# A change to a kernel

A Trainium2 kernel in Tile. Each change is traced through the code before it is run; then its result is given, and at the end why.

## The inputs

From the reference program:

~~~python
D_MODEL = 1024
BATCH = 1
SEQ = 1024
DEPTH = 1
DEC_BATCH = 8
DEC_SEQ = 4
PAST_LEN = 2048
PAGE_SIZE = 128
HEAD_DIM = 64
N_HEADS_ATTN = 8
N_HEADS_RWKV = 8
C_ATTN = N_HEADS_ATTN * HEAD_DIM
C_RWKV = N_HEADS_RWKV * HEAD_DIM
DILATIONS = ((128, 1), (512, 4), (2048, 16))
MAX_WINDOW = 2048
N_BUCKETS = 32
MAX_DISTANCE = 2048
LORA_DECAY = 32
LORA_ICLR = 32
LORA_GATE = 64
COLS_RWKV = 3 * C_RWKV + LORA_DECAY + LORA_ICLR + LORA_GATE
D_IN = 3 * C_ATTN + COLS_RWKV
PEER_HEADS = 8
PEER_KEYS = 128
PEER_EXPERTS = PEER_KEYS * PEER_KEYS
PEER_QDIM = 256
PEER_HALF = PEER_QDIM // 2
PEER_TOPK = 16
PEER_CHUNK = 256
NORM_EPS = 1e-6
GN_EPS = 64e-5
NEG_INF = -1e30
ATTN_SCALE = HEAD_DIM ** -0.5
kernel_name = 'hymba_dilated_rwkv7_peer_step'
~~~

The reference program's inputs, by name, type and shape:

~~~text
x_prompt: float32 [1, 1024, 1024]
x_sample: float32 [8, 4, 1024]
c_prompt: float32 [1, 1024]
c_sample: float32 [8, 1024]
cache_k_win: float32 [1, 8, 2048, 8, 64]
cache_v_win: float32 [1, 8, 2048, 8, 64]
state_wkv: float32 [1, 8, 8, 64, 64]
state_shift: float32 [1, 8, 1664]
ada_w: float32 [1, 1024, 6144]
ada_b: float32 [1, 6144]
norm1_g: float32 [1, 1024]
norm2_g: float32 [1, 1024]
w_in: float32 [1, 1024, 3200]
q_norm_g: float32 [1, 64]
k_norm_g: float32 [1, 64]
rel_bias: float32 [32, 8]
mu_shift: float32 [1, 1664]
w0: float32 [1, 512]
w_w2: float32 [1, 32, 512]
a0: float32 [1, 512]
w_a2: float32 [1, 32, 512]
w_g2: float32 [1, 64, 512]
k_k: float32 [1, 512]
k_a: float32 [1, 512]
r_k: float32 [1, 8, 64]
lnx_g: float32 [1, 512]
lnx_b: float32 [1, 512]
w_out: float32 [1, 1024, 1024]
w_peer_q: float32 [1, 1024, 2048]
peer_sub_keys: float32 [1, 8, 2, 128, 128]
expert_u: float32 [1, 16384, 1024]
expert_v: float32 [1, 16384, 1024]
~~~

## The kernel

This version passes the check below. Parts that the changes do not touch are left out, as marked.

~~~python
import itertools
import math
from contextlib import ExitStack
import numpy as np
import concourse.bass as bass
import concourse.tile as tile
from concourse import mybir
from concourse._compat import with_exitstack
FT = mybir.dt.float32
FR = mybir.dt.float32r
I32 = mybir.dt.int32
U32 = mybir.dt.uint32
AF = mybir.ActivationFunctionType
OP = mybir.AluOpType
AX = mybir.AxisListType
D = 1024
T = 1024
NS = 32
N = T + NS
NT = T // 128
KD = D // 128
H = 8
C = 64
# ... lines 24 to 28 left out
TOPK = 16
BIG = -1.0e30
FAR = 384
NEAR = 512
NKEY = FAR + NEAR
NKS = NKEY + NS
RECTS = ((0, 1, 16), (1, 1, 8), (2, 1, 5), (3, 1, 4), (4, 1, 3), (5, 3, 2), (8, 8, 1))
NROW = 5
NW = 3
NCV = 3
AHEAD = 3000
POOL_LO = (1, 2, 3, 4, 5, 6, 7, 8, 9)
EARLY = 1
NCAND = sum(a * b for _, a, b in RECTS)
def _bucket(d):
    d = np.asarray(d, dtype=np.int64)
    safe = np.maximum(d, 1) / 16
    large = 16 + (np.log(safe) / math.log(2048 / 16) * 16).astype(np.int64)
    return np.where(d < 16, d, np.minimum(large, 31))
def _mult(d):
    d = np.asarray(d)
    m = ((d >= 0) & (d <= 128)).astype(np.int64)
    m += (d >= 0) & (d <= 512) & (d % 4 == 0)
    m += (d >= 0) & (d <= 2048) & (d % 16 == 0)
    return m
def _shape_constants():
    f = np.float32
    i = np.arange(128)
    out = {}
    out["ident"] = np.eye(128, dtype=f)
    out["flip"] = np.eye(128, dtype=f)[::-1]
    same64 = (i[:, None] // 64) == (i[None, :] // 64)
    strict = (same64 & (i[:, None] < i[None, :])).astype(f)
    incl = (same64 & (i[:, None] <= i[None, :])).astype(f)
    out["mask_a"] = strict
    out["mask_r"] = incl
    same32 = (i[:, None] // 32) == (i[None, :] // 32)
    out["mask_o"] = (same64 & ~same32 & (i[:, None] < i[None, :])).astype(f)
    out["mask_bd"] = same64.astype(f)
    s4 = (i[:, None] // 4) == (i[None, :] // 4)
    out["bsel"] = np.stack([((2 * p + i[:, None] // 64) == np.arange(8)[None, :]) for p in range(4)], 1).reshape(128, 32).astype(f)
    out["hm"] = np.repeat((((i[:, None] // 4) % 8) == np.arange(8)[None, :])[:, :, None], 1, 2).reshape(128, 8).astype(f)
    out["halves"] = np.stack([i < 64, i >= 64], 1).astype(f)
    out["place"] = np.repeat(16384 * np.arange(NCAND, dtype=f)[None], 128, 0)
    out["tok"] = (128 * np.arange(8)[None] + i[:, None]).astype(f)
    out["qsel"] = np.tile(np.eye(32, dtype=f), (4, 1))
    d = 1023 - np.arange(1152)
    m = _mult(d)
    b = _bucket(np.maximum(d, 0))
    tab = np.zeros((33, 1152), f)
    tab[:32] = (b[None] == np.arange(32)[:, None]) & (m[None] > 0)
    tab[32] = np.where(m > 0, np.log(np.maximum(m, 1)), BIG)
    out["btab"] = tab
    pos = np.concatenate([(16 * np.arange(FAR // 4)[:, None] + np.arange(4)[None]).ravel(),
                          np.arange(2048 - NEAR, 2048)])
    oh = np.zeros((4, 32, NKS), f)
    lm = np.full((2, 4, 4, NKS), BIG, f)
    for s in range(4):
# ... lines 87 to 89 left out
        oh[s, :, :NKEY] = (bb[None] == np.arange(32)[:, None]) & (m[None] > 0)
        lm[:, :, s, :NKEY] = np.where(m > 0, np.log(np.maximum(m, 1)), BIG)
        for b in range(8):
            for s2 in range(4):
                d = s - s2
                if d >= 0:
                    oh[s, _bucket(d), NKEY + 4 * b + s2] = 1.0
                    lm[b // 4, b % 4, s, NKEY + 4 * b + s2] = math.log(float(_mult(d)))
# ... lines 98 to 108 left out
def _ap(t, offset, ap):
    return bass.AP(tensor=t.tensor, offset=t.offset + offset, ap=ap)
class _Meter:
    def __init__(self):
        self.e = dict.fromkeys(("ve", "sc", "gp", "te", "dma"), 0.0)
# ... lines 114 to 120 left out
    def add(self, eng, op, out, args):
# ... lines 122 to 124 left out
        if "dma" in op:
            gathered = op.startswith("indirect")
            if gathered:
                self.e["gp"] += 1040.0
# ... lines 129 to 133 left out
        if eng == "te":
            cost = n * 0.425 + 8 if args.dtype == FR else n * 1.67 + 5
# ... lines 136 to 156 left out
        self.meter, self.name, self.engine = meter, name, engine
# ... lines 158 to 165 left out
def tile_hybrid_step(ctx, tc, ins, outs):
    nc = tc.nc
    A = ins
    meter = _Meter()
    ve, sc, gp, te, sy = (_Metered(meter, n, e) for n, e in (("ve", nc.vector), ("sc", nc.scalar), ("gp", nc.gpsimd),
                                                               ("te", nc.tensor), ("sy", nc.sync)))
    def open_pool(es, name, side="left"):
        return es.enter_context(tc.tile_pool(name=name, bufs=1, side=side, reuse_waits="tile"))
    def open_psum(es, name, side="left", **tags):
        pool = es.enter_context(tc.tile_pool(name=name, bufs=1, space=bass.MemoryType.PSUM, side=side, reuse_waits="tile"))
# ... lines 176 to 179 left out
    dram = ctx.enter_context(tc.tile_pool(name="dram", bufs=1, space=bass.MemoryType.DRAM))
    def load(pool, name, shape=None, src=None):
        src = A["c_" + name] if src is None else src
        t = pool.tile(list(shape or src.shape), FT, name="c_" + name)
        sy.dma_start(t, src)
        return t
    def split(src, hi, lo, eng=None):
        sc.copy(hi, src)
        (eng or ve).tensor_tensor(lo, src, hi.bitcast(FT), op=OP.subtract)
    def piece(pool, src, kn, eng, bufs, wbufs):
        w = pool.tile([128, 1024], FT, tag="w", name="w", bufs=wbufs).rearrange("p (k c) -> p k c", k=kn)
        sy.dma_start(w, src)
# ... lines 192 to 194 left out
    def mm3(out, l, r, first, last):
        if len(l) == 1:
            te.matmul(out, l[0], r[0], start=first, stop=last)
            return
        te.matmul(out, l[0], r[0], start=first, stop=False)
        te.matmul(out, l[0], r[1], start=False, stop=False)
        te.matmul(out, l[1], r[0], start=False, stop=last)
    ident = load(const, "ident")
    def rsqrt(pool, x, scale, bias, shape, name, floor=None):
# ... lines 204 to 206 left out
        if floor is None:
            ve.tensor_scalar(v, x, scale, bias, op0=OP.mult, op1=OP.add)
# ... lines 209 to 212 left out
        ve.tensor_tensor(z, y, y, op=OP.mult)
        ve.scalar_tensor_tensor(z, v, -0.5, z, op0=OP.mult, op1=OP.mult)
        ve.scalar_tensor_tensor(y, z, 1.5, y, op0=OP.add, op1=OP.mult)
        return y
    par = load(const, "par", src=A["par"])
# ... lines 218 to 241 left out
    mod_d = dram.tile([9, 6 * D], FT, name="mod_d")
    qkv_d = [dram.tile([NT + 1, 128, WA], FT, name=f"{x}_d") for x in "qkv"]
    pb_d = dram.tile([NCR, 128, N + 1], FT, name="pb_d")
    mix_d = dram.tile([KD, 128, N], FT, name="mix_d")
    x1_d = dram.tile([NT + 1, 128, D], FT, name="x1_d")
    h2_d = dram.tile([NT + 1, 128, D], FT, name="h2_d")
    wq_d = dram.tile([8, 128, KD, 256], FT, name="wq_d")
    bias_d = dram.tile([H, 1152], FT, name="bias_d")
    skew_d = dram.tile([H, 128, T], FT, name="skew_d")
    eids, gates = {}, {}
    def open_picked(es, name, tiles, ring=None):
        pa = open_pool(es, name)
        eid, gate = (_Ring(lambda i, x=x, dt=dt: pa.tile([128, 128], dt, tag=x, name=f"{x}{i}", bufs=ring or len(tiles)))
                     for x, dt in (("eid", I32), ("gate", FT)))
        for i in tiles:
            eids[i], gates[i] = eid, gate
# ... lines 258 to 261 left out
    def mod_rows(pool, seg, i, tag, n, bufs=1):
        t = pool.tile([128, D], FT, tag=tag, name=tag, bufs=bufs)
        o = seg * D
        if i < NT:
            sy.dma_start(t, _ap(mod_d, o, [[0, 128], [1, D]]))
        else:
            for b in range(8):
                sy.dma_start(t[4 * b:4 * b + 4, :], _ap(mod_d, (1 + b) * 6 * D + o, [[0, 4], [1, D]]))
# ... lines 270 to 275 left out
    mask_bd = load(const, "mask_bd")
    def conditioning(pa):
        cT = load(pa, "cT", src=A["cT"])
        scT = pa.tile([128, KD, 32], FT, name="scT")
        gp.memset(scT, 0.0)
        sc.activation(scT[:, :, :9], cT, AF.Silu)
        return scT
    def ada_rows(pa, pp, scT, r, bufs):
        ps = pp("ada")
        for k in range(KD):
            for g in range(4):
                if g % 2 == 0:
                    w = pa.tile([128, 1024], FT, tag="adaw", name="adaw", bufs=bufs)
                    c0 = (4 * r + g) * 512
                    (sy if r else gp).dma_start(w, A["ada_w"][k * 128:(k + 1) * 128, c0:c0 + 1024])
# ... lines 291 to 294 left out
        bias = pa.tile([128, 512], FT, tag="adab", name="adab", bufs=2)
        for g in range(4):
            c0 = (4 * r + g) * 512
            sy.dma_start(bias[32 * g:32 * g + 32, :], _ap(A["ada_b"], c0, [[0, 32], [1, 512]]))
        md = pa.tile([128, 512], FT, tag="md", name="md", bufs=2)
        ve.tensor_tensor(md, ps, bias, op=OP.add)
        if r == 2:
            n2 = pa.tile([128, 512], FT, tag="adab", name="n2", bufs=2)
            for g in range(2):
                sy.dma_start(n2[32 * g:32 * g + 32, :], _ap(A["norm2_g"], 512 * g, [[0, 32], [1, 512]]))
            ve.scalar_tensor_tensor(md[:64], md[:64], 1.0, n2[:64], op0=OP.add, op1=OP.mult)
        for g in range(4):
            c0 = (4 * r + g) * 512
            sy.dma_start(mod_d[:, c0:c0 + 512], md[32 * g:32 * g + 9, :])
        pt = pp("ada")
        for j in range(4):
            te.transpose(pt[:, j * 128:(j + 1) * 128], md[:, j * 128:(j + 1) * 128], ident)
        v = pt.rearrange("p (j g b) -> p g j b", j=4, g=4)
        for g in range(2):
            ks = slice(4 * g, 4 * g + 4)
            if r == 0:
                sc.copy(ab1[:, 1, ks, :], v[:, g, :, :9])
                ve.scalar_tensor_tensor(ab1[:, 0, ks, :], v[:, 2 + g, :, :9], 1.0,
                                        P("n1", 4 * g, 4)[:, :, None].to_broadcast([128, 4, 9]),
                                        op0=OP.add, op1=OP.mult)
            else:
                sc.copy(ab2[:, 2 - r, ks, :], v[:, 4 - 2 * r + g, :, :9])
    def scaled(out, pt, k, ab=ab1):
        sc.activation(out, pt, AF.Identity, scale=ab[:, 0, k, 0:1], bias=ab[:, 1, k, 0:1])
    def scaled_sample(out, pt, ab):
        ve.tensor_tensor(out, pt.rearrange("p (k b s) -> p k b s", k=KD, b=8),
                         ab[:, 0, :, 1:, None].to_broadcast([128, KD, 8, 4]), op=OP.mult)
        ve.tensor_tensor(out, out, ab[:, 1, :, 1:, None].to_broadcast([128, KD, 8, 4]), op=OP.add)
    def norm_rows(pa, tiles):
# ... lines 329 to 331 left out
        for j, i in enumerate(tiles):
            sy.dma_start(x[:rows(i), j], A["x"][NS + 128 * i:NS + 128 * i + 128, :] if i < NT else A["x"][:NS, :])
        ve.memset(ss, 1.0)
        for j, i in enumerate(tiles):
            n = rows(i)
            junk = pa.tile([128, D], FT, tag="junk", name="junk", bufs=1)
            sc.activation(junk[:n], x[:n, j], AF.Square, accum_out=ss[:n, j:j + 1])
        rstd = rsqrt(pa, ss, 1.0 / D, 1e-6, [128, nt], "rstd")
        for j, i in enumerate(tiles):
            n = rows(i)
            sc.activation(x[:n, j], x[:n, j], AF.Identity, scale=rstd[:n, j:j + 1])
        return x
    def norm_in(pa, pp, tiles, put):
        x = norm_rows(pa, tiles)
        yield
        m = [j for j, i in enumerate(tiles) if i < NT]
        if tiles[0] == NT:
            pt = pp("tr")
            for k in range(KD):
                te.transpose(pt[:, k * 32:(k + 1) * 32], x[:NS, 0, k * 128:(k + 1) * 128], ident[:NS, :NS])
            hs = pa.tile([128, KD, 8, 4], FT, name="hs")
            scaled_sample(hs, pt[:, :256], ab1)
            put(slice(0, KD), slice(0, NS), hs.rearrange("p k b s -> p k (b s)"))
            yield
        c0 = NS if tiles[0] == NT else 0
        for k in range(KD):
            pt = pp("tr")
            for y, j in enumerate(m):
                te.transpose(pt[:, y * 128:(y + 1) * 128], x[:, j, k * 128:(k + 1) * 128], ident)
            n = 128 * len(m)
            hf = pa.tile([128, 512], FT, tag="hf", name="hf", bufs=2)
            scaled(hf[:, :n], pt[:, :n], k)
            put(k, slice(c0, c0 + n), hf[:, :n])
            yield
    def project(pw, pp, hT, tiles, bufs=3, wbufs=2, rbufs=1, engs=(gp,)):
        kg = pw.tile([128, C], FT, name="kg")
        sy.dma_start(kg, _ap(A["k_norm_g"], 0, [[0, 128], [1, C]]))
# ... lines 369 to 374 left out
        def w_in(c0, k0, kn):
            return piece(pw, _ap(A["w_in"], k0 * 128 * DIN + c0, [[DIN, 128], [128 * DIN, kn], [1, 1024 // kn]]), kn, next(lows), bufs, wbufs)
# ... lines 377 to 436 left out
    R = {}
# ... lines 438 to 450 left out
        R["S"] = [rc.tile([128, 4, 128], FT, name=f"S{i}") for i in range(2)]
# ... lines 452 to 465 left out
        ps = pp("rw")
# ... lines 467 to 473 left out
        ps = pp("rw")
# ... lines 475 to 479 left out
    def spread(pool, pp, rn, p, n, nj):
# ... lines 481 to 484 left out
        pn = pp("rw")
# ... lines 486 to 500 left out
        pt = pp("rw")
# ... lines 502 to 506 left out
        ve.tensor_tensor(o, o, bv, op=OP.add)
        ve.tensor_tensor(o, o, g, op=OP.mult)
# ... lines 509 to 511 left out
    def rwkv_prompt(pp, side, qs):
        n = 256
        both = (0, 1)
        for qi in qs:
            t0 = 256 * qi
            with ExitStack() as es:
# ... lines 518 to 520 left out
                with ExitStack() as e2:
# ... lines 522 to 546 left out
                    def prepare(gq):
# ... lines 548 to 579 left out
                        for u, p in enumerate(pr):
                            pn = spread(pt_, pp, rn, p, n, 2)
# ... lines 582 to 607 left out
                with ExitStack() as e3:
# ... lines 609 to 629 left out
                    tv = pm.tile([128, 16, 32], FT, name="tv")
# ... lines 631 to 760 left out
                after = ()
                for j in range(2):
# ... lines 763 to 765 left out
                    after = ((norm_out(j, ych, py), True),)
# ... lines 767 to 807 left out
    def attn_prompt(pp, side, tiles, nb=None, pa=None, wide=False):
        with ExitStack() as es:
# ... lines 810 to 836 left out
            def scores(p, j, h):
                vr, kT, qm, bt = live[p]
                nk = 128 * (tiles[j] + 1)
# ... lines 840 to 844 left out
                for c in range(npc):
# ... lines 846 to 849 left out
                    ve.tensor_tensor_reduce(out=st[:, k0:k1], in0=ps[:, :k1 - k0], in1=bt[:, h, b0:b0 + k1 - k0],
                                            scale=-1.0, scalar=3.0e38 if c == 0 else mx[:, 0:1],
                                            op0=OP.add, op1=OP.min, accum_out=mx[:, c:c + 1])
                sc.activation(st[:, :nk], st[:, :nk], AF.Exp, scale=-1.0, bias=mx[:, npc - 1:npc],
                              accum_out=live[p, j][:, h:h + 1])
                live[p, j, h] = st
            def values(p, j, h):
# ... lines 857 to 904 left out
    def attn_sample(pp, side, pa=None):
# ... lines 906 to 1027 left out
    def rwkv_sample(pp, side):
        n = NS
        with ExitStack() as es:
# ... lines 1031 to 1056 left out
            for p in range(4):
                psl = slice(p * 128, (p + 1) * 128)
                xk, r, v_ = xs[:, 4 + p], xs[:, p], xs[:, 8 + p]
                pn = spread(pm, pp, rn, p, n, 1)
# ... lines 1061 to 1081 left out
                for j, x in enumerate((kk, kka, k2, r)):
                    te.transpose(pt[:n, j * 128:(j + 1) * 128], x, ident)
                tok = pm.tile([NS, 2, 5, C], FT, tag="tok", name="tok", bufs=1)
                sc.copy(tok[:, :, :4], pt[:n].rearrange("p (a j c) -> p j a c", a=4, j=2))
                pt = pp("rw")
                te.transpose(pt[:n, :128], v_, ident)
                sc.copy(tok[:, :, 4], pt[:n, :128].rearrange("p (j c) -> p j c", j=2))
                for j in range(2):
                    sy.dma_start(_ap(samp_d, (2 * p + j) * SX + C, [[H * SX, 8], [6 * C, 4], [1, 5 * C]]),
                                 tok[:, j].rearrange("t x c -> t (x c)"))
# ... lines 1092 to 1098 left out
            for e in range(2):
                ps_ = slice(64 * e, 64 * e + 64)
                sy.dma_start(vec[ps_].rearrange("p t x c -> p t (x c)"), _ap(samp_d, 0, [[SX, 64], [6 * C, 4], [1, 5 * C]]))
                sy.dma_start(vv[ps_], _ap(samp_d, 5 * C + 32 * e, [[SX, 64], [6 * C, 4], [1, 32]]))
# ... lines 1103 to 1107 left out
            bc = lambda a, t: vec[:, t, a, None, :].to_broadcast(full)
            for t in range(4):
                ve.tensor_tensor(t1, st, bc(1, t), op=OP.mult)
                ve.tensor_reduce(sa, t1, axis=AX.X, op=OP.add, negate=True)
                gp.tensor_tensor(st, st, bc(0, t), op=OP.mult)
                yield
                gp.tensor_tensor(t1, sa[:, :, None].to_broadcast(full), bc(2, t), op=OP.mult)
                gp.tensor_tensor(st, st, t1, op=OP.add)
                yield
                gp.tensor_tensor(t1, vv[:, t, :, None].to_broadcast(full), bc(3, t), op=OP.mult)
                gp.tensor_tensor(st, st, t1, op=OP.add)
                yield
                ve.tensor_tensor(t1, st, bc(4, t), op=OP.mult)
                ve.tensor_reduce(yv[:, t], t1, axis=AX.X, op=OP.add)
                yield
            sy.dma_start(outs["wkv_s"], st.rearrange("p a b -> p (a b)"))
            for e in range(2):
                sy.dma_start(_ap(ys_d, 32 * e, [[4 * C, 64], [C, 4], [1, 32]]), yv[64 * e:64 * e + 64])
            y = pm.tile([128, WA], FT, tag="vec", name="yts", bufs=1)
            for b in range(8):
                sy.dma_start(y[4 * b:4 * b + 4].rearrange("s (h c) -> s h c", h=H),
                             _ap(ys_d, b * H * 4 * C, [[C, 4], [4 * C, H], [1, C]]))
            group_norm(pm, pp, y, NS, bv, g, 0)
            yield
    def weights(pa, src, bufs=NW):
        for k in range(0, KD, 2):
            w = pa.tile([128, 2, 256], FT, tag="w", name="w", bufs=bufs)
            sy.dma_start(w, src(k))
            for j in range(2):
                yield k + j, w[:, j]
    def shared_banks(pp, tiles):
        bk = [pp("mm") for _ in range((len(tiles) + 1) // 2)]
        return {i: (bk[j // 2][:, 256 * (j % 2):256 * (j % 2) + 256], j % 2 == 0) for j, i in enumerate(tiles)}
    def project_out(pa, pp, tiles, new_x1, new_h2, bufs=NW):
        ms, x1s = {}, {}
        for j, i in enumerate(tiles):
            n, c0 = rows(i), col0(i)
            ms[i] = pa.tile([128, KD, n], FT, tag=f"m{j}", name="m", bufs=1)
            sy.dma_start(ms[i], mix_d[:, :, c0:c0 + n].rearrange("k p t -> p k t"))
# ... lines 1147 to 1149 left out
        for cq in range(4):
            s_ = slice(256 * cq, 256 * cq + 256)
            g1s = {}
            for i in tiles:
# ... lines 1154 to 1156 left out
                if i == NT:
                    for b in range(8):
                        sy.dma_start(g1[4 * b:4 * b + 4, :], _ap(mod_d, (1 + b) * 6 * D + 2 * D + 256 * cq, [[0, 4], [1, 256]]))
                else:
                    sy.dma_start(g1, _ap(mod_d, 2 * D + 256 * cq, [[0, 128], [1, 256]]))
# ... lines 1162 to 1164 left out
            for k, w in weights(pa, lambda k: _ap(A["w_out"], k * 128 * D + 256 * cq, [[D, 128], [128 * D, 2], [1, 256]]), bufs):
# ... lines 1166 to 1168 left out
            for i in tiles:
                n = rows(i)
                t = pa.tile([128, 256], FT, tag="tr", name="t", bufs=1)
# ... lines 1172 to 1174 left out
        for j, i in enumerate(tiles):
# ... lines 1176 to 1180 left out
            sc.activation(t[:n], x1[:n], AF.Square, accum_out=ss[:n])
# ... lines 1182 to 1184 left out
            sc.activation(t[:n], x1[:n], AF.Identity, scale=rs[:n])
# ... lines 1186 to 1191 left out
            if i == NT:
                pt = pp("mm")
                for k in range(KD):
                    te.transpose(pt[:, k * n:(k + 1) * n], t[:n, k * 128:(k + 1) * 128], ident[:n, :n])
                scaled_sample(h2.rearrange("p k (b s) -> p k b s", s=4), pt[:, :KD * n], ab2)
            else:
                for q in range(2):
                    pt = pp("mm")
                    for k in range(4):
                        te.transpose(pt[:, k * 128:(k + 1) * 128], t[:, (4 * q + k) * 128:(4 * q + k + 1) * 128], ident)
                    for k in range(4):
                        scaled(h2[:, 4 * q + k], pt[:, k * 128:(k + 1) * 128], 4 * q + k, ab2)
            if i not in dense_set:
                t = pa.tile([128, D], FT, tag=tag, name="t2", bufs=1)
                for q in range(2):
                    pt = pp("mm")
                    for k in range(4):
                        te.transpose(pt[:n, k * 128:(k + 1) * 128], h2[:, 4 * q + k], ident)
                    sc.copy(t[:n, 512 * q:512 * q + 512], pt[:n])
                sy.dma_start(h2_d[i, :n, :], t[:n])
            yield
    def fold_keys(pa, pp, bufs):
        for hp_ in range(16):
# ... lines 1215 to 1219 left out
            for q in range(2):
# ... lines 1221 to 1224 left out
                sc.copy(st[:, 4 * q:4 * q + 4], ps.rearrange("p (k t) -> p k t", k=4))
            sy.dma_start(wq_d[hp_ // 2, :, :, hp_ % 2 * 128:hp_ % 2 * 128 + 128], st)
            yield
    def route_scores(pa, pp, h2, tops, bufs=NW):
        whole = [i for i in h2 if i < NT]
# ... lines 1230 to 1245 left out
    def best(pa, ps, v, iu, g):
        r = pa.tile([128, 2, 128], FT, tag="tr", name="tr", bufs=1)
# ... lines 1248 to 1258 left out
    def open_tops(es, name, tiles, side="left", ring=None):
        pa = open_pool(es, name, side)
        make = lambda x, dt: _Ring(lambda i: pa.tile([128, 16, TOPK], dt, tag=x, name=f"{x}{i}", bufs=ring or len(tiles)))
        return make("tv", FT), make("ti", U32)
    def open_pick(es, side="left"):
        pa = open_pool(es, "pick", side)
        return pa, load(pa, "place")
    def route_pick(pick, tops, i, eng=ve):
        pa, place = pick
        nh = H if i < NT else 2
        v, iu = (x[i][:, :2 * nh] for x in tops)
        eid, gate = (x[i][i][:, :TOPK * nh] for x in (eids, gates))
# ... lines 1271 to 1278 left out
        for i0, ni, nj in RECTS:
            for x, y in ((cand, v4), (cid, f4)):
                ve.tensor_tensor(x[:, :, o:o + ni * nj].rearrange("p h (i j) -> p h i j", i=ni),
                                 y[:, :, 0, i0:i0 + ni, None].to_broadcast([128, nh, ni, nj]),
                                 y[:, :, 1, None, :nj].to_broadcast([128, nh, ni, nj]), op=OP.add)
            o += ni * nj
        code = cid.bitcast(I32)
        ve.tensor_tensor(code, cid, place[:, None, :].to_broadcast([128, nh, NCAND]), op=OP.add)
# ... lines 1287 to 1300 left out
        pf = pa.tile([128, H, TOPK], I32, tag="te", name="te", bufs=1)[:, :nh]
        ve.tensor_scalar(pf, pu.bitcast(I32), 14, None, op0=OP.logical_shift_left)
        sh = [128, TOPK, NCAND]
        eqs = []
        for h in range(nh + 1):
            if h < nh:
                eq = pa.tile(sh, I32, tag="tq", name="tq", bufs=2)
                eqs.append(eq)
                eng.tensor_tensor(eq, code[:, h, None, :].to_broadcast(sh), pf[:, h, :, None].to_broadcast(sh), op=OP.subtract)
            if h:
                ve.tensor_reduce(eid[:, TOPK * (h - 1):TOPK * h], eqs[h - 1].bitcast(U32), axis=AX.X, op=OP.min)
# ... lines 1312 to 1314 left out
        ve.tensor_tensor(gv, top, top[:, :, :1].to_broadcast([128, nh, TOPK]), op=OP.subtract)
        sc.activation(gate, gate, AF.Exp)
        ve.tensor_reduce(gs, gv, axis=AX.X, op=OP.add)
        ve.reciprocal(gs, gs)
        ve.tensor_tensor(gv, gv, gs[:, :, None].to_broadcast([128, nh, TOPK]), op=OP.mult)
        yield
    def gathered(gat, table, idx):
        t = gat.tile([128, D], FT, tag="row", name="row", bufs=NROW)
        gp.indirect_dma_start(out=t, out_offset=None, in_=table,
                              in_offset=bass.IndirectOffsetOnAxis(ap=idx, axis=0))
        return t
    def expert_dots(gat, pg, eid, gate, h2, npick):
        hp2 = pg("gh", D)
        sc.copy(hp2, h2)
        co = gat.tile([128, 128], FT, tag="co", name="co", bufs=2)
        dots[eid.tensor.name] = co
        for j in range(npick):
            t = gathered(gat, A["expert_u"], eid[:, j:j + 1])
            ve.tensor_tensor_reduce(out=t, in0=t, in1=hp2, scale=1.0, scalar=0.0, op0=OP.mult, op1=OP.add,
                                    accum_out=co[:, j:j + 1])
# ... lines 1335 to 1348 left out
    def gather_u(gat, pg, i):
        h2 = gat.tile([128, D], FT, tag="row", name="h2", bufs=NROW)
        sy.dma_start(h2, h2_d[i])
        yield from expert_dots(gat, pg, eids[i][i], gates[i][i], h2, 128)
    def sum_rows(gat, acc, co, eid, npick):
        for j in range(npick):
            t = gathered(gat, A["expert_v"], eid[:, j:j + 1])
# ... lines 1356 to 1360 left out
    def gather_v(gat, acc_bank, i):
        eid = eids[i][i]
        acc = acc_bank()
        yield from sum_rows(gat, acc, dots[eid.tensor.name], eid, 128)
        finish(gat, acc, i, 128)
        yield
    def gather_sample(gat, pg, acc_bank):
        eid, gate = eids[NT][NT], gates[NT][NT]
# ... lines 1369 to 1371 left out
        yield from expert_dots(gat, pg, eid, gate, h2, 32)
        acc = acc_bank()
        yield from sum_rows(gat, acc, dots[eid.tensor.name], eid, 32)
        part = gat.tile([128, D], FT, tag="row", name="part", bufs=NROW)
        sc.copy(part, acc)
        qsel = load(gat, "qsel")
        tot = acc_bank()
        for hf in range(2):
            te.matmul(tot[:NS, 512 * hf:512 * hf + 512], qsel, part[:, 512 * hf:512 * hf + 512], start=True, stop=True)
        finish(gat, tot, NT, NS)
# ... lines 1382 to 1387 stand in the diff
        ve.memset(z, 0.0)
        for b in range(0, 128, 8):
# ... lines 1390 to 1401 stand in the diff
            ve.scalar_tensor_tensor(junk, ef, ef[:, j:j + 1], gts, op0=OP.is_equal, op1=OP.mult, accum_out=sm[:, j:j + 1])
# ... lines 1403 to 1412 stand in the diff
    def dense(pa, pp, acc, h2T, tiles):
        nt = len(tiles)
        n = 128 * nt
        NG = 4
        C_, V_, G_ = {}, {}, {}
        gate2 = {}
        def hidden(b):
            uh = pa.tile([128, KD, 128], FR, tag="uh", name="uh", bufs=2)
            ul = pa.tile([128, KD, 128], FR, tag="ul", name="ul", bufs=2)
            for x in range(2):
                ks = slice(4 * x, 4 * x + 4)
                u = pa.tile([128, 4, 128], FT, tag="u", name="u", bufs=3)
                sy.dma_start(u, A["uT"][b, :, ks])
                split2(u, uh[:, ks], ul[:, ks], 8 + b % 2)
            ch = pa.tile([128, n], FR, tag="ch", name="ch", bufs=NG + EARLY)
            cl = pa.tile([128, n], FR, tag="cl", name="cl", bufs=NG + EARLY)
# ... lines 1429 to 1435 stand in the diff
                    mm3(ps[:, :n // 2], (uh[:, k], ul[:, k]), [x[:, k, cs] for x in h2T], k == 0, k == KD - 1)
                t = ps[:, :n // 2]
                sc.activation(t, t, AF.Gelu)
                ve.tensor_tensor(t, t, G_[h][:, b % 4], op=OP.mult)
                split(t, ch[:, cs], cl[:, cs])
            C_[b] = (ch, cl)
        def values(grp, dh):
            for b in range(NG * grp, NG * grp + NG):
                v = pa.tile([128, 512], FT, tag="v", name="v", bufs=2)
                sy.dma_start(v, A["expert_v"][128 * b:128 * b + 128, 512 * dh:512 * dh + 512])
                vh = pa.tile([128, 512], FR, tag="vh", name="vh", bufs=5)
                vl = pa.tile([128, 512], FR, tag="vl", name="vl", bufs=5)
                split2(v, vh, vl, b % 8)
                V_[b, dh] = (vh, vl)
        def output(grp, dh, tt):
# ... lines 1451 to 1460 left out
            i, cs = tiles[tt], slice(512 * dh, 512 * dh + 512)
            if tt == 0:
                gate2[dh] = pa.tile([128, 512], FT, tag="act", name="g2", bufs=2)
                sy.dma_start(gate2[dh], _ap(mod_d, 5 * D + 512 * dh, [[0, 128], [1, 512]]))
# ... lines 1465 to 1473 left out
        for grp in range(ngrp):
# ... lines 1475 to 1477 left out
            values(grp, 0)
# ... lines 1479 to 1481 left out
            for dh in range(2):
                if dh:
                    values(grp, 1)
# ... lines 1485 to 1487 left out
    set_1, set_2, set_3 = [NT, 0, 1], [2, 3, 4, 5], [6, 7]
    chain = itertools.chain
# ... lines 1490 to 1496 left out
    hT3_d = dram.tile([128, KD, n3], FT, name="hT3_d")
    def into(hT):
        def put(k, cs, x):
            split(x, hT[0][:, k, cs], hT[1][:, k, cs])
        return put
    def into_dram(k, cs, x):
# ... lines 1503 to 1506 left out
    hT2 = operands(hp2, "hT2", set_2)
    hp1 = open_pool(es, "h_1")
    hT1 = operands(hp1, "hT1", set_1)
    with es:
        pn = open_pool(es, "norm1", "right")
        pa = open_pool(es, "ada", "right")
        pw = open_pool(es, "proj1")
        pp = open_psum(es, "proj1p", pj=2, ada=1, tr=2, fb=2)
        scT = conditioning(pa)
        z = pw.tile([128, NCR], FT, name="zero1")
        ve.memset(z, 0.0)
        sy.dma_start(_ap(pb_d, NS, [[N + 1, 128], [128 * (N + 1), NCR], [1, 1]]), z[:, :, None])
        g = norm_in(pn, pp, set_1, into(hT1))
        next(g)
        run(ada_rows(pa, pp, scT, 0, 5))
        run(g)
        rest = chain(clear_gates(pw), norm_in(pn, pp, set_2, into(hT2)), norm_in(pn, pp, set_3, into_dram))
        bias = attn_bias(open_pool(es, "pbias", "right"), pp)
        next(bias)
        run(weave((project(pw, pp, hT1, columns(set_1), 4, 3, 2, (ve, gp)), False), (chain(rest, bias), False)))
    first.close()
    er = ExitStack()
    rc = open_pool(er, "rconst", "right")
    sample_consts(rc)
    delta_consts(rc)
    with ExitStack() as es:
        pw = open_pool(es, "proj2")
        pp = open_psum(es, "proj2p", pj=2, rw=3, py=1, rs=2)
        rs = lambda tag: pp("rs")
        def late():
            yield from attn_prompt(rs, "left", [0, 1])
            with ExitStack() as e2:
                pa = open_pool(e2, "ada2")
                scT = conditioning(pa)
                yield from ada_rows(pa, rs, scT, 1, 2)
        run(weave((project(pw, pp, hT2, columns(set_2), 4, 2, 1), False), (rwkv_prompt(pp, "right", (0,)), True),
                  (late(), False)))
    h2_.close()
    with ExitStack() as es:
        pw = open_pool(es, "proj3")
        hT3 = operands(pw, "hT3", set_3)
        pp = open_psum(es, "proj3p", pj=2, rw=3, py=1, ada=1, fk=1)
        pa = open_pool(es, "ada2")
        scT = conditioning(pa)
        for k in range(KD):
            hf = pw.tile([128, n3], FT, tag="h3", name="h3", bufs=2)
            sy.dma_start(hf, hT3_d[:, k])
            split(hf, hT3[0][:, k], hT3[1][:, k])
        run(weave((project(pw, pp, hT3, columns(set_3), 2, 2, 1, (gp, ve)), False), (rwkv_prompt(pp, "right", (1,)), True),
                  (chain(ada_rows(pa, pp, scT, 2, 4), fold_keys(pa, pp, 2)), False)))
# ... lines 1557 to 1561 left out
            yield
    open_picked(ctx, "picked_5", [5])
    h2_f = dram.tile([128, KD, NDENSE], FT, name="h2_f")
    hcol = {i: 128 * i for i in dense_set}
    with ExitStack() as es:
        ps4 = open_psum(es, "frontp", at=3, sp=2)
        p_at = lambda tag: ps4(tag if tag == "sp" else "at")
        p_fr = lambda tag: ps4("at")
        ed = ExitStack()
        pp = open_psum(ed, "deltap", rw=2, py=1)
        open_picked(es, "picked_A", dense_set, 2)
        ps_ = open_pool(es, "spread")
        tok = load(ps_, "tok")
        tops = open_tops(es, "tops_A", dense_set, ring=2)
        pick = open_pick(es)
        def delta():
            yield from rwkv_prompt(pp, "right", (2,))
            ready.add("q2")
            yield from rwkv_prompt(pp, "right", (3,))
            ready.add("q3")
        pf = open_pool(es, "front")
        ea = ExitStack()
        pa_ = open_pool(ea, "attn_A")
        h2A = {}
        def new_h2(i):
# ... lines 1587 to 1593 left out
        def front():
            for i in dense_set + [5]:
                yield from until(("mix", i))
                if i > 3:
                    yield from until("q2")
                yield from project_out(pf, p_fr, [i], new_x1, new_h2)
# ... lines 1600 to 1602 left out
        def scores():
            for i in dense_set + [5]:
                yield from until(("h2", i))
                if i > 1:
                    yield from until(i - 2)
                yield from route_scores(pf, p_fr, {i: h2A[i]}, tops)
                ready.add(("scores", i))
        def attention():
            for tiles in ([2, 3], [4], [5]):
                yield from attn_prompt(p_at, "left", tiles, pa=pa_)
                ready.update(("mix", i) for i in tiles)
        def picks():
            for i in dense_set + [5]:
                yield from until(("scores", i))
                yield from route_pick(pick, tops, i, gp)
                ready.add(i)
        def spreads():
            for i in dense_set:
                yield from until(i)
                yield from spread_gates(ps_, i, 128 * i)
        ready.update((("mix", 0), ("mix", 1)))
        att = attention()
        streams = [front(), scores(), picks(), spreads()]
        run(weave((delta(), True), fill=streams + [att]))
        ed.close()
        er.close()
        with ExitStack() as e2:
            other = open_psum(e2, "otherp", at=2, rs=1)
            px = lambda tag: other("at")
            def last():
                yield from att
                ea.close()
                yield from attn_prompt(px, "left", [6, 7], wide=True)
            sample_consts(open_pool(e2, "sconst", "right"))
            pc = open_pool(e2, "atts", "right")
            rest = weave(*((g, c) for g, c in zip(streams, (True, True, False, False))), (last(), True))
            run(weave((rwkv_sample(lambda tag: other("rs"), "right"), True), (attn_sample(lambda tag: other("rs"), "right", pc), True), fill=[rest]))
            run(rest)
    open_picked(ctx, "picked", [NT, 6, 7])
    hpd = open_pool(ctx, "h2T", "right")
    h2T = [hpd.tile([128, KD, NDENSE], FR, name=f"h2T{s}") for s in range(2)]
    pa = open_pool(ctx, "dense")
# ... lines 1645 to 1653 left out
    def routed(pp, tiles, side):
        with ExitStack() as e2:
# ... lines 1656 to 1658 left out
            with ExitStack() as e3:
                yield from project_out(open_pool(e3, "frontB", side), pp, tiles, x1.get, h2.get, 2)
            tops = open_tops(e2, "tops_B", tiles, side)
            with ExitStack() as e3:
                yield from route_scores(open_pool(e3, "routeB", side), pp, h2, tops, 5)
            pick = open_pick(e2, side)
            for i in tiles:
                yield from route_pick(pick, tops, i, gp)
# ... lines 1667 to 1671 left out
    def gather_all():
        yield from gather_u(gat, pg, 5)
        yield from gather_v(gat, bank_g, 5)
        yield from until(NT)
        yield from gather_sample(gat, pg, bank_g)
        yield from until("all")
        yield from gather_u(gat, pg, 6)
        yield from weave((gather_v(gat, bank_a, 6), False), (gather_u(gat, pg, 7), False))
        yield from gather_v(gat, bank_g, 7)
    some = gather_all()
    with ExitStack() as es:
        pp = open_psum(es, "backp2", at=2)
        p_at = lambda tag: pp("at")
        run(weave((routed(p_at, [6, 7, NT], "right"), True), fill=[some, all_experts]))
    ready.add("all")
    banks = open_psum(ctx, "gatp2", ga=1)
    run(weave((some, False), fill=[all_experts]))
    run(all_experts)
def _layout(i):
# ... lines 1691 to 1721 left out
    pos = np.concatenate([(16 * np.arange(FAR // 4)[:, None] + np.arange(4)[None]).ravel(),
                          np.arange(2048 - NEAR, 2048)])
# ... lines 1724 to 1733 left out
def kernel(**inputs):
    from concourse import bacc
    from concourse.bass_utils import run_bass_kernel_spmd
    arrays = _layout(inputs)
    nc = bacc.Bacc("TRN2", target_bir_lowering=False, num_devices=1)
    ia = {n: nc.dram_tensor("in_" + n, a.shape, mybir.dt.from_np(a.dtype), kind="ExternalInput").ap()
# ... lines 1740 to 1751 left out
~~~

## The check

Each version is built for the chip and then run in the instruction-level simulator with its race detector on. The run must end, and the outputs must be finite and agree with the reference within bounds. A version can fail by a data race, a semaphore race, a deadlock, NaN or inf, wrong values, a read of memory that it has not written, or a refusal by the build. The simulator fills memory that was never written with NaN and refuses most reads of bytes that still belong to an earlier tile. Tile gives a tile its slot at its first write; tiles of one tag take their slots in the order in which the code first writes them, while other ready work may be reordered; a deadlock over slots is found when the kernel is built. The race detector takes semaphore waits and drains, with what follows from them, as order. Queue order serves between TensorE's matmuls and transposes, except in the row-tile case below; on another engine it does not order a compute instruction's write after an earlier compute instruction's read, whatever the distance. It also counts as data races, when nothing orders them, two engines on one PSUM bank and 32-partition quadrant, reads included; two matmuls from different row tiles of one tiling mode into one bank and quadrant; and two Pool instructions in which different Q7 cores both read or both write the same 16 partitions, the cores being counted from each operand's start partition. A wait on an engine's compute instruction covers its earlier compute instructions. Most reads of SBUF or PSUM bytes last written under another tensor's name are refused, padding included.

## Change 1, to the kernel above

~~~diff
--- before.py
+++ after.py
@@ -1382,6 +1382,10 @@
         yield
     NDENSE = 640
     g_d = dram.tile([128, 128, NDENSE], FT, name="g_d")
+    cleared, placed = [], []
+    def after(ins, earlier):
+        for x in earlier:
+            tc.add_manual_dep(ins, x.name, mybir.DependencyInfo(mybir.DependencyClass.Sync, mybir.DependencyReason.DATA))
     g_flat = g_d.rearrange("b e (t o) -> (b e t) o", o=1)
     def clear_gates(pa):
         z = pa.tile([128, 1024], FT, name="zero_g")
@@ -1390,12 +1394,14 @@
             for q in range(5):
                 sy.dma_start(_ap(g_d, b * 128 * NDENSE + q * 128 * 1024, [[1024, 128], [1, 1024]]), z)
             yield
+        cleared.append(ve.memset(z, 0.0).ins)
     def spread_gates(pa, i, c0):
         eid, gts = eids[i][i], gates[i][i]
         ef = pa.tile([128, 128], FT, tag="ef", name="ef", bufs=1)
         ve.tensor_copy(ef, eid)
         at = pa.tile([128, 128], I32, tag="sat", name="sat", bufs=2)
-        ve.tensor_scalar(at, ef, float(NDENSE), tok[:, i:i + 1], op0=OP.mult, op1=OP.add)
+        a = ve.tensor_scalar(at, ef, float(NDENSE), tok[:, i:i + 1], op0=OP.mult, op1=OP.add)
+        after(a.ins, cleared)
         sm = pa.tile([128, 128], FT, tag="ssum", name="ssum", bufs=2)
         junk = pa.tile([128, 128], FT, tag="sjunk", name="sjunk", bufs=1)
         for j in range(128):
@@ -1403,10 +1409,13 @@
             if j % 32 == 31:
                 yield
         for j in range(128):
-            gp.indirect_dma_start(out=g_flat, out_offset=bass.IndirectOffsetOnAxis(ap=at[:, j:j + 1], axis=0),
-                                  in_=sm[:, j:j + 1], in_offset=None)
+            put = gp.indirect_dma_start(out=g_flat, out_offset=bass.IndirectOffsetOnAxis(ap=at[:, j:j + 1], axis=0),
+                                        in_=sm[:, j:j + 1], in_offset=None)
+            tc.declare_no_dep(put.ins, group=f"puts{i}", reason="places differ, or values do not")
+            tc.add_to_no_dep_group(f"puts{i}", put.ins)
             if j % 4 == 3:
                 yield
+        placed.append(ve.memset(sm, 0.0).ins)
     def split2(src, hi, lo, j):
         sc.copy(hi, src)
         (gp if j in POOL_LO else ve).tensor_tensor(lo, src, hi.bitcast(FT), op=OP.subtract)
@@ -1429,7 +1438,8 @@
             for h in range(2):
                 if b % 4 == 0:
                     G_[h] = pa.tile([128, 4, n // 2], FT, tag="g", name="g", bufs=3)
-                    sy.dma_start(G_[h], g_d[b:b + 4, :, n // 2 * h:n // 2 * (h + 1)].rearrange("b e t -> e b t"))
+                    g = sy.dma_start(G_[h], g_d[b:b + 4, :, n // 2 * h:n // 2 * (h + 1)].rearrange("b e t -> e b t"))
+                    after(g.ins, placed)
                 cs = slice(h * n // 2, (h + 1) * n // 2)
                 ps = pp("d")
                 for k in range(KD):
~~~

### Trace

1. The diff, hunk by hunk.
- Hunk 1: lists `cleared`, `placed` and a helper `after` that adds a Sync/DATA manual edge from `ins` to each earlier instruction's name. No memory.
- Hunk 2a: `ve.memset(z, 0.0)` at the end of `clear_gates`, tile `zero_g` [128,1024] fp32 in pool `proj1`; recorded in `cleared`.
- Hunk 2b: the `tensor_scalar` that writes `at` (tag `sat`, bufs 2) gets an edge to `cleared`.
- Hunk 3: each of 128 scatters into `g_flat` calls `declare_no_dep` with group `puts{i}`, then joins it; a `ve.memset(sm, 0.0)` (tag `ssum`, bufs 2) follows, recorded in `placed`.
- Hunk 4: each load of `G_[h]` (tag `g`, bufs 3) from `g_d` gets edges to all of `placed`.

2. Legality and space. No tile is added and no PSUM bank is touched. Both memsets are VectorE writes of fp32 SBUF tiles from partition 0 over 128 partitions, which is legal. `ve`, `gp` and `sy` are `_Metered` wrappers, and the new code needs them to return the builder's instruction with `.ins`; the wrapper's body (lines 158 to 165) is left out. The Trainium skill does not say what `declare_no_dep` and `add_to_no_dep_group` accept. By their arguments they drop edges between members of one group only.

3. The memset on `z`. Is it ordered after the zeroing DMAs? The loop runs b = 0, 8, ..., 120 and q = 0..4, so 80 DMAs read `z`. One block of 8 rows of `g_d` is 8·128·640 = 655,360 elements, and 5·128·1024 = 655,360, so the counts agree. The last trip (b=120, q=4) starts at 9,830,400 + 524,288 = 10,354,688 and ends at 10,485,760 = 128·128·640. The new memset writes what those DMAs read, a write after read that Tile tracks and turns into waits on their completion. The generator is inside `rest`, which `run(weave(...))` exhausts within `with es:`, so `proj1` is still open when the memset is traced. `cleared` then holds one entry, well before `spreads()` is traced.

4. The edge from `at` to `cleared`. Could it form a cycle? Both are VectorE instructions; the memset belongs to the first phase and depends only on the first `ve.memset(z, 0.0)` and the 80 loads from `z`. Nothing in `spread_gates` feeds it. The direction matters: `after(ins, earlier)` passes the later instruction first and the earlier name second, and the helper's names say the first waits on the second. With that reading the chain is zeroing DMAs → memset → `at` → scatter (which reads `at[:, j:j+1]`). The tracked write-after-write on `g_d` from zeroing to scatter is not removed either, as the zeroing DMAs are in no group. Zeroing precedes every scatter by two routes.

5. Scatters within one tile, now unordered among themselves. Which bytes does each write? `at[p, j] = ef[p, j]·640 + tok[p, i]` with `tok[p, i] = 128i + p`. The largest value, for `dense_set` columns up to 639, is 16383·640 + 639 = 10,485,759, below 2^24 = 16,777,216, so fp32 holds it exactly and it is the last element of `g_flat`. Within one DMA j the 128 partitions have different tokens, so the indices are unique, which is what the Trainium skill's page "DMA: Bandwidth & Descriptors" requires of a scatter.

6. Can two DMAs j ≠ j' of one tile hit the same element? That needs `eid[p, j] == eid[p, j']` for some token p. The 128 columns are 8 heads × `TOPK` 16. Picks inside one head are distinct pairs, but each head picks from the same 16,384 experts independently. The code expects such repeats: `scalar_tensor_tensor(junk, ef, ef[:, j:j+1], gts, op0=is_equal, op1=mult, accum_out=sm[:, j:j+1])` sums the gates of all equal ids so that duplicates carry one value. Cross-head pairs per token: 128·127/2 − 8·120 = 8128 − 960 = 7168. With uniform picks that is 7168/16384 ≈ 0.44 repeats per token, about 56 per tile of 128 and 280 over 640 tokens. The chance of none is negligible.

7. What orders such a pair? Before the change Tile chained each scatter behind the earlier writes of `g_flat`. After it, put 0 opens the group, put 1 is excused from put 0, and put 127 from puts 0..126. The remaining waits of put j are on `at` and on `sm[:, j]`, both VectorE products, which say nothing about another DMA's landing. Does the GpSimd queue order them? The same page of the Trainium skill states that a later descriptor may finish its write before an earlier one on the same queue, and that only the completion semaphore gives order. The `yield` every 4 puts only interleaves other streams, and those streams' GpSimd work (such as `route_pick` with `gp`) has no dependency on a put's completion. A builder might reuse DMA semaphores and so order distant puts; that is not printed. Columns of neighbouring heads, such as j=15 and j=16, are adjacent in issue, and pairs within a few positions across the 7 head boundaries still number tens per token, giving on the order of one to several real collisions over 640 tokens even for a short window.

8. The values of such a pair are equal: both columns reduce the same masked `gts` row in the same order. The data in `g_d` would be right on any landing order, so F and E are not in play here. The check, however, counts two accesses to the same memory that nothing orders, and names no exception for equal values. The reason string "or values do not" concedes the overlap. A duplicate expert is therefore an unordered write-write on DRAM. If the detector takes the whole `g_flat` pattern as the footprint, puts 0 and 1 of tile 0 already conflict.

9. Across tiles. Groups `puts0`..`puts4` are separate, so tracked edges on `g_d` between tiles stay; besides, tile i writes only columns 128i..128i+127 of each row, so no bytes are shared.

10. The memset on `sm`. It writes after 128 reads by the puts, each tracked per tile, so it waits on their completion. With `ssum` at 2 slots, tile 2's first accumulate takes tile 0's slot after this memset releases it; the memset needs only tile 0's puts, which need nothing from tile 2. No slot cycle arises. Later VectorE work may stall behind it, yet the puts' inputs precede it on that queue.

11. The loads of `G_[h]`. `dense` runs after the `with ExitStack() as es` block whose `run(rest)` exhausts `spreads()`, so `placed` has all entries. Loads at b = 0, 4, ..., 124, h = 0, 1 each wait on all memsets, hence on all puts. Read-after-write on `g_d` is covered, and every byte read was zeroed under the name `g_d`.

12. Weighing. Zeroing-to-scatter and scatter-to-load orders are closed by steps 4, 10 and 11; no deadlock, space or unwritten-read fault shows. A refusal over the new calls is possible but rests on unprinted code. The one fault that the printed lines show is the removal of order between scatters that, through repeated experts across heads, write the same element of `g_d`. It escapes if the detector honours the declared group or ignores equal-valued indirect writes, which the check's description does not grant, or if reused DMA semaphores order every colliding pair. The forecast is a data race among the puts of the first spread tile.

Verdict before the run: it fails with a data race (chance of passing: 42 in 100).

### Result

The version failed with a data race.

~~~text
RaceCondition: Single-core race (core 0)
WRITE(g_d_88) without proper synchronization with prior op WRITE(g_d_88) that updates DMASW4_49 to 512, but this WRITE only waited on DMASW4_49 >= 496. Both are SDMA packets (numbered per (queue, engine) ring, over the whole run, in the order their producers registered them): prior is packet #252 on SWDGE queue 0 (qPoolDynamic) engine 8; current is packet #258 on SWDGE queue 0 (qPoolDynamic) engine 8: same ring (engine 8), but no packet from #252 up to (not including) #258 carries DMB or WB, and a bit on the later packet itself orders nothing before it. Remedy: DMB or WB on the earlier packet  [cut]
Prior Instruction I-11861 :  PL DMACopy wait:S[DMASW4_49]>=496 out=[dt.float32@g_d_88_set:[[1, 10485760], [1, 1]]] in=[dt.float32@ssum_8040_set+92:[[128, 128], [1, 1]], dt.int32@sat_8038_set+92:[[128, 128], [1, 1]], R[Pool_last_index_11859]] queue=qPoolDynamic mode=Copy oob_is_err=True cce_op=AluOpType.bypass single_packet=False ant_dge_precooked=False  update:S[DMASW4_49]+=16
Current Instruction I-11896 :  PL DMACopy wait:S[DMASW2_49]>=512 out=[dt.float32@g_d_88_set:[[1, 10485760], [1, 1]]] in=[dt.float32@ssum_8040_set+98:[[128, 128], [1, 1]], dt.int32@sat_8038_set+98:[[128, 128], [1, 1]], R[Pool_last_index_11894]] queue=qPoolDynamic mode=Copy oob_is_err=True cce_op=AluOpType.bypass single_packet=False ant_dge_precooked=False  update:S[DMASW2_49]+=16
~~~

## Trying a fix

Steps 6 to 8 found this. I-11861 is the prior write with `ssum` column 92, head 5; I-11896 is the current one with column 98, head 6. The current waits only on DMASW2_49, while the prior raises DMASW4_49 to 512. Each head's 16 puts need a completion fence before the next head.

~~~diff
--- before.py
+++ after.py
@@ -1409,12 +1409,16 @@
             if j % 32 == 31:
                 yield
+        fence = []
         for j in range(128):
             put = gp.indirect_dma_start(out=g_flat, out_offset=bass.IndirectOffsetOnAxis(ap=at[:, j:j + 1], axis=0),
                                         in_=sm[:, j:j + 1], in_offset=None)
-            tc.declare_no_dep(put.ins, group=f"puts{i}", reason="places differ, or values do not")
+            tc.declare_no_dep(put.ins, group=f"puts{i}", reason="places differ within a head, heads are fenced")
             tc.add_to_no_dep_group(f"puts{i}", put.ins)
+            after(put.ins, fence)
+            if j % TOPK == TOPK - 1:
+                fence = [ve.memset(sm[:, j + 1 - TOPK:j + 1], 0.0).ins]
             if j % 4 == 3:
                 yield
-        placed.append(ve.memset(sm, 0.0).ins)
+        placed.extend(fence)
     def split2(src, hi, lo, j):
         sc.copy(hi, src)
~~~

Each fence overwrites 16 columns that its head's puts read, so it waits on their completion, and every put of the next head waits on the fence. Within a head the experts differ, so its puts stay free. Eight fences chain, and the last covers all 128 puts for the loads of `G_[h]`. The memsets touch no column that a later put reads. The risk is a manual edge on a Pool DMA being handled unexpectedly, or a second hidden race. Chance of passing: 80 in 100.

The patched version passed the check.

The patched version passed; it was not run on a chip. It cures the fault: puts of different heads in a tile, the only ones that can name one element for a token, now have a fence on completion between them. That the 16 experts of one head differ rests in part on lines of the key and expert selection that are left out; the pass agrees with it for the inputs of the check. The pass does not show `placed.extend(fence)` or the `cleared` edge sufficient alone. The patch gives up overlap between heads of one tile and keeps it within a head. The printed code shows no other place to mend.

## Why change 1 failed

The deciding rule is in the message, and the Trainium skill's page "DMA: Bandwidth & Descriptors" agrees: one ring does not order two writes, the completion semaphore does. In the passing kernel Tile's tracked write-after-write waits on `g_d` protected these scatters; `tc.declare_no_dep` with `tc.add_to_no_dep_group` removed them within a tile.

Colliding puts carry the same `is_equal` sum, so either landing order leaves the same value and likely only the checker objects; not run on a chip.

The trace in hindsight. Step 7 decided it; steps 6 and 8 supplied the overlap. One sentence of step 7 is shown too strong: it says that the remaining waits of put j are on `at` and `sm[:, j]`, while both printed puts wait on a DMA semaphore. Its guess about reused DMA semaphores is borne out: each printed put waits on the semaphore that it then raises, which did not order this pair. The failing run settles that the detector does not honour the group and that the wrappers return `.ins`, which step 2 left open. Step 8's conditional, "puts 0 and 1 of tile 0 already conflict", is not what was reported. That favours a real collision, and so does the pass of the patched version, which leaves the puts within a head in the group. Step 12's "first spread tile" was a guess that the message does not confirm.

To carry over. Where a change declares scatters into one DRAM tensor independent, check whether the index data can name one element in two of them; equal values do not order the writes, and neither does a shared DMA queue.
